# A change to a kernel

A Trainium2 kernel in Tile. Each change is traced through the code before it is run; then its result is given, and at the end why.

## The inputs

From the reference program:

~~~python
D_MODEL = 1024
BATCH = 1
SEQ = 2048
DEPTH = 1
DEC_BATCH = 1
DEC_SEQ = 32
PAST_LEN = 256
CHUNK = 64
N_PREV_CHUNKS = 8
BAND_CHUNKS = N_PREV_CHUNKS + 1
MIX_WIDTH = D_MODEL
A_WIDTH = MIX_WIDTH // 2
A_HEAD_DIM = 64
A_HEADS = A_WIDTH // A_HEAD_DIM
MAX_REL = 128
N_REL = 2 * MAX_REL + 1
B_WIDTH = MIX_WIDTH - A_WIDTH
B_HEAD_DIM = 64
B_HEADS = B_WIDTH // (2 * B_HEAD_DIM)
B_V_DIM = 2 * B_HEAD_DIM
ROPE_THETA = 500000.0
ROPE_DIM = B_HEAD_DIM // 4
EPS = 1e-6
Q_BLOCK = 128
IN_COLS = 4 * A_WIDTH + 4 * B_WIDTH
IN_SPLITS = tuple(int(v) for v in np.cumsum([A_WIDTH] * 4 + [B_WIDTH] * 4)[:-1])
kernel_name = "hybrid_chunkband_diffattn_stream_step"
_drawn_inputs = setup_inputs
def setup_inputs(seed: int = 0) -> dict:
    key = jax.random.key(seed)
    ks = jax.random.split(key, 17)
    a_keep = min(N_PREV_CHUNKS * CHUNK, PAST_LEN)
    nrm = lambda k, shape, sc: jax.random.normal(k, shape, jnp.float32) * sc
    return {
        'x_prompt': nrm(ks[0], (BATCH, SEQ, D_MODEL), 1.0),
        'x_sample': nrm(ks[1], (DEC_BATCH, DEC_SEQ, D_MODEL), 1.0),
        'cache_a_k': nrm(ks[2], (DEPTH, DEC_BATCH, a_keep, A_HEADS, A_HEAD_DIM), 1.0),
        'cache_a_v': nrm(ks[3], (DEPTH, DEC_BATCH, a_keep, A_HEADS, A_HEAD_DIM), 1.0),
        'cache_b_k': nrm(ks[4], (DEPTH, DEC_BATCH, PAST_LEN, B_HEADS, 2, B_HEAD_DIM), 1.0),
        'cache_b_v': nrm(ks[5], (DEPTH, DEC_BATCH, PAST_LEN, B_HEADS, B_V_DIM), 1.0),
        'norm_gain': 1.0 + nrm(ks[6], (DEPTH, D_MODEL), 0.05),
        'w_in': nrm(ks[7], (DEPTH, D_MODEL, IN_COLS), D_MODEL ** -0.5),
        'w_out': nrm(ks[8], (DEPTH, MIX_WIDTH, D_MODEL), MIX_WIDTH ** -0.5),
        'rel_bias': nrm(ks[9], (DEPTH, A_HEADS, N_REL), 0.1),
        'lambda_q1': nrm(ks[10], (DEPTH, B_HEAD_DIM), 0.1),
        'lambda_k1': nrm(ks[11], (DEPTH, B_HEAD_DIM), 0.1),
        'lambda_q2': nrm(ks[12], (DEPTH, B_HEAD_DIM), 0.1),
        'lambda_k2': nrm(ks[13], (DEPTH, B_HEAD_DIM), 0.1),
        'subln_gain': 1.0 + nrm(ks[14], (DEPTH, B_V_DIM), 0.05),
        'final_gain': 1.0 + nrm(ks[15], (D_MODEL,), 0.05),
    }
def setup_inputs(seed=0):
    import zlib
    import numpy as np
    out = dict(_drawn_inputs(seed))
    spreads = {}
    factors = {'rel_bias': 21.615, 'lambda_q1': 8.0, 'subln_gain': 3.574, 'lambda_q2': 3.622}
    for name, (base, spread) in spreads.items():
        noise = np.random.default_rng([zlib.crc32(name.encode()), seed]).standard_normal(out[name].shape)
        drawn = base * np.exp(spread * noise) if base else spread * noise
        out[name] = __import__('jax').numpy.asarray(drawn.astype(out[name].dtype))
    for name, factor in factors.items():
        out[name] = (out[name] * factor).astype(out[name].dtype)
    return out
~~~

## The kernel

This version passes the check below.

~~~python
from contextlib import ExitStack, contextmanager
import concourse.bass as bass
import concourse.tile as tile
from concourse import mybir
from concourse.masks import make_identity
from concourse._compat import with_exitstack
F32 = mybir.dt.float32
F32R = mybir.dt.float32r
AF = mybir.ActivationFunctionType
ALU = mybir.AluOpType
AX = mybir.AxisListType
P = 128
D = 1024
SEQ = 2048
NS = 32
PAST = 256
KT = D // P
NT = SEQ // P
NCH = NT // 2
EPS = 1e-6
LAMBDA_INIT = 0.2
NEG = -1.0e30
BAND = 640
SK = PAST + NS
@with_exitstack
def hybrid_step(
    ctx: ExitStack,
    tc: tile.TileContext,
    x_p: bass.AP,
    x_t: bass.AP,
    x_s: bass.AP,
    cak: bass.AP,
    cav: bass.AP,
    cbk: bass.AP,
    cbv: bass.AP,
    norm_gain: bass.AP,
    w_in: bass.AP,
    w_out: bass.AP,
    bias_p: bass.AP,
    bias_s: bass.AP,
    lams: bass.AP,
    subln: bass.AP,
    final_gain: bass.AP,
    rope_c: bass.AP,
    rope_s: bass.AP,
    y_p: bass.AP,
    y_s: bass.AP,
    akp: bass.AP,
    avp: bass.AP,
    bkp: bass.AP,
    bvp: bass.AP,
    aks: bass.AP,
    avs: bass.AP,
    bks: bass.AP,
    bvs: bass.AP,
):
    nc = tc.nc
    PE, DVE, ACT, POOL, SP = nc.tensor, nc.vector, nc.scalar, nc.gpsimd, nc.sync
    x_pv = x_p.rearrange("b s d -> (b s) d")
    x_sv = x_s.rearrange("b s d -> (b s) d")
    y_pv = y_p.rearrange("b s d -> (b s) d")
    y_sv = y_s.rearrange("b s d -> (b s) d")
    cakv = cak.rearrange("l b s h e -> (l b s) (h e)")
    cavv = cav.rearrange("l b s h e -> (l b s) (h e)")
    cbkv = cbk.rearrange("l b s h m e -> (l b s) (h m e)")
    cbvv = cbv.rearrange("l b s h e -> (l b s) (h e)")
    akpv = akp.rearrange("l b s h e -> (l b s) (h e)")
    avpv = avp.rearrange("l b s h e -> (l b s) (h e)")
    bkpv = bkp.rearrange("l b s h m e -> (l b s) (h m e)")
    bvpv = bvp.rearrange("l b s h e -> (l b s) (h e)")
    aksv = aks.rearrange("l b s h e -> (l b s) (h e)")
    avsv = avs.rearrange("l b s h e -> (l b s) (h e)")
    bksv = bks.rearrange("l b s h m e -> (l b s) (h m e)")
    bvsv = bvs.rearrange("l b s h e -> (l b s) (h e)")
    const = ctx.enter_context(tc.tile_pool(name="const", bufs=1))
    pool = ctx.enter_context(tc.tile_pool(name="work", bufs=2))
    psum = ctx.enter_context(tc.tile_pool(name="ps", bufs=1, space=bass.MemoryType.PSUM))
    dram = ctx.enter_context(tc.tile_pool(name="scratch", bufs=1, space=bass.MemoryType.DRAM))
    @contextmanager
    def ahead(n):
        tc.cur_priority -= n
        yield
        tc.cur_priority += n
    def e_tile(name):
        return pool.tile([P, 512], F32, name=name, tag="e", bufs=16)
    def row_tiles(name):
        return [e_tile(name + "0"), e_tile(name + "1")]
    def st_tile(name, n, bufs=4):
        return pool.tile([P, n], F32, name=name, tag=name, bufs=bufs)
    def s_psum():
        return psum.tile([P, 512], F32, name="s_ps", tag="s", bufs=3)
    def t_psum():
        return psum.tile([P, 512], F32, name="t_ps", tag="t", bufs=2)
    def o_psum():
        return psum.tile([P, 512], F32, name="o_ps", tag="o", bufs=1)
    def z_psum():
        return psum.tile([P, 512], F32, name="z_ps", tag="z", bufs=2)
    ACT.preload_act_table_set("natural_log_exp_and_others")
    ident = const.tile([P, P], F32, name="ident")
    make_identity(nc, ident)
    onesd = const.tile([P, P], F32, name="onesd")
    DVE.memset(onesd, 1.0 / P)
    eps_t = const.tile([P, 1], F32, name="eps_t")
    DVE.memset(eps_t, EPS)
    one_t = const.tile([P, 1], F32, name="one_t")
    DVE.memset(one_t, 1.0)
    ropec = const.tile([P, NT + 1, 16], F32, name="ropec")
    ropes = const.tile([P, NT + 1, 16], F32, name="ropes")
    gcol = const.tile([P, 1], F32, name="gcol")
    nlam = const.tile([P, 1], F32, name="nlam")
    hTs = const.tile([P, KT, 2 * NS], F32R, name="hTs")
    oTs = const.tile([P, KT, 2 * NS], F32R, name="oTs")
    qh = [const.tile([P, 2, 256], F32R, name=f"qh{i}") for i in range(2)]
    ql = [const.tile([P, 2, 256], F32R, name=f"ql{i}") for i in range(2)]
    for t in ql:
        POOL.memset(t[64:128, 0, :].bitcast(F32), 0.0)
        POOL.memset(t[0:64, 1, :].bitcast(F32), 0.0)
    rsd = const.tile([P, NT], F32, name="rsd")
    lamc = const.tile([2 * NS, 1], F32, name="lamc")
    DVE.memset(lamc, 1.0)
    qzs = const.tile([P, 2, NS], F32, name="qzs")
    POOL.memset(qzs, 0.0)
    hT_d = [dram.tile([P, 2, KT, 256], F32R, name=f"hTd{t}", tag=f"hTd{t}") for t in range(NCH)]
    rs_d = [dram.tile([1, 256], F32, name=f"rsd{t}", tag=f"rsd{t}") for t in range(NCH)]
    oT_d = [dram.tile([P, 2, KT, 256], F32R, name=f"oTd{t}", tag=f"oTd{t}") for t in range(NCH)]
    def dma_here(**kw):
        tc.keep_in_program_order(SP.dma_start(**kw))
    def small_loads():
        dma_here(out=ropec, in_=rope_c)
        dma_here(out=ropes, in_=rope_s)
        dma_here(out=gcol, in_=subln)
        DVE.tensor_scalar(gcol, gcol, 1.0 - LAMBDA_INIT, 0.0, ALU.mult, ALU.add)
        lt = e_tile("lt")
        lv = lt[:, 0:256].rearrange("p (a e) -> p a e", a=4)
        dma_here(out=lt[:, 0:256], in_=lams.broadcast_to([P, 256]))
        lp = lt[:, 256:384].rearrange("p (a e) -> p a e", a=2)
        DVE.tensor_tensor(lp, lv[:, 0:4:2, :], lv[:, 1:4:2, :], ALU.mult)
        ls = st_tile("ls", 2, 1)
        DVE.tensor_reduce(ls, lp, AX.X, ALU.add)
        le = st_tile("le", 2, 1)
        ACT.activation(le, ls, AF.Exp)
        DVE.scalar_tensor_tensor(nlam, le[:, 1:2], LAMBDA_INIT, le[:, 0:1], ALU.subtract, ALU.subtract)
        ACT.copy(out=lamc[NS:2 * NS], in_=nlam[NS:2 * NS])
    def raw_w(wsrc, k, ea):
        raw = pool.tile([P, BAND], F32, name="wraw", tag="ea", bufs=4)[:, 0:512] if ea else e_tile("wraw")
        SP.dma_start(out=raw, in_=wsrc[k])
        return raw
    def load_w(wsrc, cur_b, gain=None, tags=(("w", 10),) * KT, raws=None):
        his, los = [], []
        for k in range(KT):
            raw = raw_w(wsrc, k, cur_b) if raws is None else raws[k]
            tag, bufs = tags[k]
            w = pool.tile([P, 2, 512], F32R, name="w", tag=tag, bufs=bufs)
            hi, lo = w[:, 0, :], w[:, 1, :]
            g = 1.0 if gain is None else gain[:, k:k + 1]
            if raws is not None:
                ACT.activation(hi, raw, AF.Copy, scale=g)
                DVE.scalar_tensor_tensor(lo, raw, g, hi.bitcast(F32), ALU.mult, ALU.subtract)
            elif cur_b and gain is not None and k % 2 == 0:
                ACT.activation(hi, raw, AF.Copy, scale=g)
                POOL.tensor_scalar(raw, raw, g, 0.0, ALU.mult, ALU.add)
                POOL.tensor_tensor(lo, raw, hi.bitcast(F32), ALU.subtract)
            else:
                POOL.tensor_scalar(hi, raw, g, 0.0, ALU.mult, ALU.add)
                DVE.scalar_tensor_tensor(lo, raw, g, hi.bitcast(F32), ALU.mult, ALU.subtract)
            his.append(hi)
            los.append(lo)
        return his, los
    def rstd_of(ss, n, rows=P, out=None):
        v = st_tile("rv", 1)
        DVE.tensor_scalar(v[0:rows], ss[0:rows], 1.0 / n, EPS, ALU.mult, ALU.add)
        ln = st_tile("rln", 1, 2)
        ACT.activation(ln[0:rows], v[0:rows], AF.Ln)
        r = st_tile("rr", 1, 2)
        ACT.activation(r[0:rows], ln[0:rows], AF.Exp, scale=-0.5)
        q = st_tile("rq", 1, 2)
        DVE.scalar_tensor_tensor(q[0:rows], r[0:rows], r[0:rows, 0:1], v[0:rows], ALU.mult, ALU.mult)
        DVE.tensor_scalar(q[0:rows], q[0:rows], -0.5, 1.5, ALU.mult, ALU.add)
        r2 = st_tile("rr2", 1) if out is None else out
        DVE.tensor_tensor(r2[0:rows], r[0:rows], q[0:rows], ALU.mult)
        return r2
    def load_x(src, rows):
        xt = row_tiles("xt")
        for j in range(2):
            SP.dma_start(out=xt[j][0:rows], in_=src[:, j * 512:(j + 1) * 512])
        return xt
    def norm_rows(xt, rows):
        junk = e_tile("junk")
        ss = st_tile("ss", 2)
        for j in range(2):
            ACT.activation(junk[0:rows], xt[j][0:rows], AF.Square, accum_out=ss[0:rows, j:j + 1])
        s1 = st_tile("ss1", 1)
        DVE.tensor_tensor(s1[0:rows], ss[0:rows, 0:1], ss[0:rows, 1:2], ALU.add)
        r = rstd_of(s1, D, rows)
        for j in range(2):
            x = xt[j][0:rows]
            POOL.tensor_scalar(x, x, r[0:rows, 0:1], 0.0, ALU.mult, ALU.add)
        return xt
    def ht_tile():
        return pool.tile([P, 2, KT, 256], F32R, name="hT", tag="hT", bufs=2)
    def load_xT(c, js=range(4)):
        xs = [e_tile("xT").rearrange("p (k t) -> p k t", k=2) for _ in js]
        for x, j in zip(xs, js):
            SP.dma_start(out=x, in_=x_t[c, :, 2 * j:2 * j + 2, :])
        return xs
    def load_rows(c):
        return [load_x(x_pv[t * P:(t + 1) * P, :], P) for t in (2 * c, 2 * c + 1)]
    def rb_tile():
        return pool.tile([P, 256], F32, name="rb", tag="rb", bufs=2)
    def row_scales(c, rows):
        for tt in range(2):
            t = 2 * c + tt
            ss = st_tile("ss", 2)
            for j in range(2):
                x = rows[tt][j]
                ACT.activation(x, x, AF.Square, accum_out=ss[:, j:j + 1])
            s1 = st_tile("ss1", 1)
            DVE.tensor_tensor(s1, ss[:, 0:1], ss[:, 1:2], ALU.add)
            rstd_of(s1, D, P, rsd[:, t:t + 1])
        tp = t_psum()
        for tt in range(2):
            t = 2 * c + tt
            PE.transpose(out=tp[:, tt * P:(tt + 1) * P], in_=rsd[:, t:t + 1].broadcast_to([P, P]), identity=ident)
        rb = rb_tile()
        DVE.tensor_copy(out=rb, in_=tp[:, 0:256])
        SP.dma_start(out=rs_d[c], in_=rb[0:1])
        return rb
    def load_scales(c):
        rb = rb_tile()
        SP.dma_start(out=rb, in_=rs_d[c].broadcast_to([P, 256]))
        return rb
    def make_hT(c, loaded):
        xs, rows = loaded
        with ahead(250):
            hT = ht_tile()
            for j, xv in enumerate(xs):
                ks = slice(2 * j, 2 * j + 2)
                ACT.copy(out=hT[:, 0, ks, :], in_=xv)
                POOL.tensor_tensor(hT[:, 1, ks, :], xv, hT[:, 0, ks, :].bitcast(F32), ALU.subtract)
            rb = row_scales(c, rows)
            SP.dma_start(out=hT_d[c].bitcast(F32), in_=hT.bitcast(F32))
        return hT, rb
    def make_hTs():
        h = norm_rows(load_x(x_sv, NS), NS)
        tp = t_psum()
        for k in range(KT):
            j = k % 4
            PE.transpose(out=tp[:, k * NS:(k + 1) * NS], in_=h[k // 4][0:NS, j * P:(j + 1) * P], identity=ident[0:NS, 0:NS])
        tv = tp[:, 0:KT * NS].rearrange("p (k t) -> p k t", k=KT)
        ACT.copy(out=hTs[:, :, 0:NS], in_=tv)
        DVE.tensor_tensor(hTs[:, :, NS:2 * NS], tv, hTs[:, :, 0:NS].bitcast(F32), ALU.subtract)
    def load_T(src):
        hT = ht_tile()
        SP.dma_start(out=hT[:, 0].bitcast(F32), in_=src[:, 0].bitcast(F32))
        SP.dma_start(out=hT[:, 1].bitcast(F32), in_=src[:, 1].bitcast(F32))
        return hT
    def project(hT, tt, W, zp, cols):
        his, los = W
        ts = slice(tt * P, (tt + 1) * P)
        for k in range(KT):
            PE.matmul(zp, hT[:, 0, k, ts], his[k][:, cols], start=(k == 0), stop=False)
            PE.matmul(zp, hT[:, 0, k, ts], los[k][:, cols], start=False, stop=False)
            PE.matmul(zp, hT[:, 1, k, ts], his[k][:, cols], start=False, stop=(k == KT - 1))
    def project_T(hT, W, zp, cols):
        his, los = W
        for k in range(KT):
            PE.matmul(zp, his[k][:, cols], hT[:, 0, k, :], start=(k == 0), stop=False)
            PE.matmul(zp, his[k][:, cols], hT[:, 1, k, :], start=False, stop=False)
            PE.matmul(zp, los[k][:, cols], hT[:, 0, k, :], start=False, stop=(k == KT - 1))
    def project_s(T, W, zp):
        his, los = W
        for k in range(KT):
            PE.matmul(zp[0:2 * NS], T[:, k, :], his[k], start=(k == 0), stop=False)
            PE.matmul(zp[0:2 * NS], T[:, k, :], los[k], start=False, stop=(k == KT - 1))
    def rope(zv, ct, st, rows, n):
        ta = pool.tile([P, 2, 4, 16], F32, name="ropet", tag="ropet", bufs=1)
        tb = pool.tile([P, 2, 4, 16], F32, name="ropeu", tag="ropeu", bufs=1)
        tav, tbv = ta[0:rows, 0:n], tb[0:rows, 0:n]
        sh = [rows, n, 4, 16]
        DVE.tensor_tensor(tav, zv[:, :, :, 0:16], ct.unsqueeze(2).broadcast_to(sh), ALU.mult)
        sh = [rows, n, 4, 8]
        DVE.tensor_tensor(tbv[:, :, :, 0:8], zv[:, :, :, 8:16], st[:, :, 0:8].unsqueeze(2).broadcast_to(sh), ALU.mult)
        DVE.tensor_tensor(tbv[:, :, :, 8:16], zv[:, :, :, 0:8], st[:, :, 8:16].unsqueeze(2).broadcast_to(sh), ALU.mult)
        DVE.tensor_tensor(zv[:, :, :, 0:16], tav, tbv, ALU.add)
    def silu(g, rows, n, by=None):
        gt_full = pool.tile([P, 256], F32, name="gate", tag="gate", bufs=3)
        ga_full = pool.tile([P, 256], F32, name="gabs", tag="gabs", bufs=2)
        gt, ga = gt_full[0:rows, 0:n], ga_full[0:rows, 0:n]
        if by is None:
            DVE.tensor_copy(out=gt, in_=g)
        else:
            DVE.tensor_tensor(gt, g, by, ALU.mult)
        ACT.activation(ga, gt, AF.Abs)
        ACT.activation(ga, ga, AF.Exp, scale=-1.0)
        ACT.activation(ga, ga, AF.Ln, bias=one_t[0:rows])
        DVE.scalar_tensor_tensor(ga, gt, 0.0, ga, ALU.min, ALU.subtract)
        ACT.activation(ga, ga, AF.Exp)
        POOL.tensor_tensor(gt, gt, ga, ALU.mult)
        return gt_full
    parity = [0]
    def chunk_qkv(u, isB, c, hR, W, kss, vts):
        hT, rb = hR
        z = pool.tile([P, 2, 384], F32, name="z", tag="z", bufs=2)
        z0 = 0 if isB else 128
        for tt in range(2):
            zp = z_psum()
            project(hT, tt, W, zp[:, z0:384], slice(z0, 384))
            ACT.activation(z[:, tt, z0:384], zp[:, z0:384], AF.Copy, scale=rsd[:, 2 * c + tt:2 * c + tt + 1])
        if not isB:
            qp = z_psum()
            project_T(hT, W, qp[:, 0:256], slice(0, 128))
            DVE.tensor_tensor(qp[:, 0:256], qp[:, 0:256], rb, ALU.mult)
        i = u % 4
        if isB:
            zr = z[:, :, 0:256].rearrange("p t (g e) -> p t g e", g=4)
            rope(zr, ropec[:, 2 * c:2 * c + 2, :], ropes[:, 2 * c:2 * c + 2, :], P, 2)
        for tt in range(2):
            t = 2 * c + tt
            if isB:
                SP.dma_start(out=bkpv[t * P:(t + 1) * P, i * P:(i + 1) * P], in_=z[:, tt, 128:256])
                SP.dma_start(out=bvpv[t * P:(t + 1) * P, i * P:(i + 1) * P], in_=z[:, tt, 256:384])
            elif t >= 12:
                r0 = (t - 12) * P
                SP.dma_start(out=akpv[r0:r0 + P, i * P:(i + 1) * P], in_=z[:, tt, 128:256])
                SP.dma_start(out=avpv[r0:r0 + P, i * P:(i + 1) * P], in_=z[:, tt, 256:384])
        with ahead(150):
            tp = t_psum()
            for tt in range(2):
                PE.transpose(out=tp[:, tt * P:(tt + 1) * P], in_=z[:, tt, 128:256], identity=ident)
                if isB:
                    PE.transpose(out=tp[:, 256 + tt * P:256 + (tt + 1) * P], in_=z[:, tt, 0:128], identity=ident)
            if c % 2 == 0:
                kss.append(pool.tile([P, 2, 512], F32R, name="ks", tag="ks", bufs=5))
            ks = kss[c // 2][:, :, (c % 2) * 256:(c % 2 + 1) * 256]
            tk = tp[:, 0:256]
            tq = tp[:, 256:512] if isB else qp[:, 0:256]
            par = parity[0]
            parity[0] ^= 1
            QH, QL = qh[par], ql[par]
            lo_, hi_ = slice(0, 64), slice(64, 128)
            ACT.copy(out=ks[lo_, 0, :], in_=tk[lo_])
            ACT.copy(out=ks[hi_, 1, :], in_=tk[hi_])
            DVE.tensor_tensor(ks[hi_, 0, :], tk[lo_], ks[lo_, 0, :].bitcast(F32), ALU.subtract)
            DVE.tensor_tensor(ks[lo_, 1, :], tk[hi_], ks[hi_, 1, :].bitcast(F32), ALU.subtract)
            ACT.activation(QH[lo_, 0, :], tq[lo_], AF.Copy, scale=0.125)
            ACT.activation(QH[hi_, 0, :], tq[lo_], AF.Copy, scale=0.125)
            ACT.activation(QH[lo_, 1, :], tq[hi_], AF.Copy, scale=0.125)
            ACT.activation(QH[hi_, 1, :], tq[hi_], AF.Copy, scale=0.125)
            DVE.scalar_tensor_tensor(QL[lo_, 0, :], tq[lo_], 0.125, QH[lo_, 0, :].bitcast(F32), ALU.mult, ALU.subtract)
            DVE.scalar_tensor_tensor(QL[hi_, 1, :], tq[hi_], 0.125, QH[hi_, 1, :].bitcast(F32), ALU.mult, ALU.subtract)
        yield QH, QL
        with ahead(-30):
            gp = z_psum()
            project_T(hT, W, gp[:, 0:256], slice(384, 512))
        if c % 2 == 0:
            vtt = pool.tile([P, 4, 2, P], F32R, name="vt", tag="vt", bufs=5)
            vts.append(vtt[:, 0:2])
            vts.append(vtt[:, 2:4])
        vt = vts[c]
        zv = z[:, :, 256:384]
        if isB:
            vh, vl = vt[:, :, 0, :], vt[:, :, 1, :]
            POOL.tensor_scalar(vh, zv, 1.0, 0.0, ALU.mult, ALU.add)
            POOL.tensor_tensor(vl, zv, vh.bitcast(F32), ALU.subtract)
        else:
            for m in range(2):
                src = zv[:, :, 64 * m:64 * m + 64]
                vh = vt[:, :, m, 64 * m:64 * m + 64]
                vl = vt[:, :, m, 64 - 64 * m:128 - 64 * m]
                POOL.tensor_scalar(vh, src, 1.0, 0.0, ALU.mult, ALU.add)
                DVE.tensor_tensor(vl, src, vh.bitcast(F32), ALU.subtract)
        gate = silu(gp[:, 0:256], P, 256, rb)
        yield gate
    def qk(sp, QH, QL, ks, m, tt, k0, k1):
        if k1 - k0 == 1:
            if k0 % 2:
                k0 -= 1
            else:
                k1 += 1
        qs = slice(tt * P, (tt + 1) * P)
        w = (k1 - k0) * P
        kc = slice(k0 * P, k1 * P)
        PE.matmul(sp[:, 0:w], QH[:, m, qs], ks[:, m, kc], start=True, stop=False)
        PE.matmul(sp[:, 0:w], QL[:, m, qs], ks[:, m, kc], start=False, stop=True)
        return k0
    def split_p(blocks, kind):
        ph = pool.tile([P, 4, P], F32R, name="ph", tag="ph", bufs=2)
        pl = pool.tile([P, 4, P], F32R, name="pl", tag="pl", bufs=2)
        tp = t_psum()
        for i, b in enumerate(blocks):
            PE.transpose(out=tp[:, i * P:(i + 1) * P], in_=b, identity=ident)
        n = len(blocks)
        tv = tp[:, 0:n * P].rearrange("p (b t) -> p b t", b=n)
        hv, lv = ph[:, 0:n, :], pl[:, 0:n, :]
        ACT.copy(out=hv, in_=tv)
        DVE.tensor_tensor(lv, tv, hv.bitcast(F32), ALU.subtract)
        cut = {"full": 2, "diag": 2, "first": 1}[kind]
        return [(t[:, 0:cut, :], t[:, cut:n, :]) for t in (ph, pl)]
    def emit_pv(ops, first, last, prio):
        wide = [k for k, o in enumerate(ops) if o[0].shape[1] == 256]
        a, z = wide[0], wide[-1]
        seq = [a] + [k for k in range(len(ops)) if k != a and k != z] + [z]
        for n, k in enumerate(seq):
            o, v, p = ops[k]
            with ahead(prio):
                PE.matmul(o, v, p, start=(first and n == 0), stop=(last and n == len(seq) - 1))
    def cols_of(kind, kk):
        return slice(128, 256) if (kind, kk) == ("diag", 1) else slice(0, 128) if (kind, kk) == ("first", 0) else slice(0, 256)
    def finish_o(u, c, gate, o_src, isB):
        og = pool.tile([P, 256], F32, name="og", tag="og", bufs=2)
        POOL.tensor_tensor(og, o_src, gate, ALU.mult)
        oT = pool.tile([P, 2, 256], F32R, name="oT", tag="oT", bufs=1)
        ACT.copy(out=oT[:, 0, :], in_=og)
        POOL.tensor_tensor(oT[:, 1, :], og, oT[:, 0, :].bitcast(F32), ALU.subtract)
        SP.dma_start(out=oT_d[c][:, :, u, :].bitcast(F32), in_=oT.bitcast(F32))
    def subnorm(ob, n, src=None):
        sq = pool.tile([P, 256], F32, name="sq", tag="sq", bufs=1)
        op, vp = ob[:, 0:n] if src is None else src, ob[:, 256:256 + n]
        ACT.activation(sq[:, 0:n], op, AF.Square)
        PE.matmul(vp, onesd, sq[:, 0:n], start=True, stop=True)
        rs = pool.tile([P, 256], F32, name="rs", tag="rs", bufs=1)
        ACT.activation(rs[:, 0:n], vp, AF.Ln, bias=eps_t)
        ACT.activation(rs[:, 0:n], rs[:, 0:n], AF.Exp, scale=-0.5)
        on = pool.tile([P, 256], F32, name="on", tag="on", bufs=1)
        DVE.scalar_tensor_tensor(on[:, 0:n], op, gcol[:, 0:1], rs[:, 0:n], ALU.mult, ALU.mult)
        return on
    def softmax_diff(nb, nmx, sm, rows=P):
        a = st_tile("da", 8, 3)
        av = a.rearrange("p (m b) -> p m b", m=2)[0:rows, :, 0:nb]
        r = st_tile("dr", 2)
        if nb == 1:
            DVE.reciprocal(av, sm)
            DVE.tensor_scalar(av[:, 1], av[:, 1], nlam[0:rows, 0:1], 0.0, ALU.mult, ALU.add)
            return av
        nm = st_tile("dn", 2)
        DVE.tensor_reduce(nm[0:rows], nmx, AX.X, ALU.min)
        f = st_tile("df", 8)
        fv = f.rearrange("p (m b) -> p m b", m=2)[0:rows, :, 0:nb]
        DVE.tensor_tensor(fv, nm[0:rows].unsqueeze(2).broadcast_to([rows, 2, nb]), nmx, ALU.subtract)
        ACT.activation(fv, fv, AF.Exp)
        fs = st_tile("dfs", 8)
        fsv = fs.rearrange("p (m b) -> p m b", m=2)[0:rows, :, 0:nb]
        DVE.tensor_tensor(fsv, fv, sm, ALU.mult)
        DVE.tensor_reduce(r[0:rows], fsv, AX.X, ALU.add)
        DVE.reciprocal(r[0:rows], r[0:rows])
        DVE.tensor_scalar(r[0:rows, 1:2], r[0:rows, 1:2], nlam[0:rows, 0:1], 0.0, ALU.mult, ALU.add)
        DVE.tensor_tensor(av, fv, r[0:rows].unsqueeze(2).broadcast_to([rows, 2, nb]), ALU.mult)
        return av
    def attn_b(u, c, kss, vts, QH, QL):
        kss = list(kss)
        attn = []
        vts = list(vts)
        for tt in range(2):
            t = 2 * c + tt
            nk = (t + 1) * P
            nb = (nk + 511) // 512
            nmx = st_tile("nmx", 8, 3).rearrange("p (m b) -> p m b", m=2)
            sm = st_tile("sm", 8, 3).rearrange("p (m b) -> p m b", m=2)
            es = []
            for b in range(nb):
                w = min(512, nk - b * 512)
                eb = []
                for m in range(2):
                    sp = s_psum()
                    qk(sp, QH, QL, kss[b], m, tt, 0, w // P)
                    if b == nb - 1:
                        DVE.memset(sp[0:64, w - 64:w], NEG)
                    DVE.tensor_reduce(nmx[:, m, b:b + 1], sp[:, 0:w], AX.X, ALU.max, negate=True)
                    e = e_tile("e")
                    ACT.activation(e[:, 0:w], sp[:, 0:w], AF.Exp, bias=nmx[:, m, b:b + 1], accum_out=sm[:, m, b:b + 1])
                    eb.append(e)
                es.append((eb, w))
            av = softmax_diff(nb, nmx[:, :, 0:nb], sm[:, :, 0:nb])
            row = []
            for b, (eb, w) in enumerate(es):
                POOL.tensor_scalar(eb[0][:, 0:w], eb[0][:, 0:w], av[:, 0, b:b + 1], 0.0, ALU.mult, ALU.add)
                if b in (1, 3):
                    ACT.activation(eb[1][:, 0:w], eb[1][:, 0:w], AF.Copy, scale=av[:, 1, b:b + 1])
                    POOL.tensor_tensor(eb[1][:, 0:w], eb[1][:, 0:w], eb[0][:, 0:w], ALU.add)
                else:
                    DVE.scalar_tensor_tensor(eb[1][:, 0:w], eb[1][:, 0:w], av[:, 1, b:b + 1], eb[0][:, 0:w], ALU.mult, ALU.add)
                row.append(eb[1])
            attn.append(row)
        gate, vtc = yield
        vts = vts[:c] + [vtc]
        def blk(tt, kt):
            return attn[tt][kt // 4][:, (kt % 4) * P:(kt % 4 + 1) * P]
        op = o_psum()
        for kp in range(c + 1):
            k0, k1 = 2 * kp, 2 * kp + 1
            kind = "full" if kp < c else "diag"
            if kp < c:
                pts = split_p([blk(0, k0), blk(1, k0), blk(0, k1), blk(1, k1)], kind)
            else:
                pts = split_p([blk(0, k0), blk(1, k0), blk(1, k1)], kind)
            new = []
            for kk in range(2):
                o = op[:, cols_of(kind, kk)]
                vh, vl = vts[kp][:, kk, 0, :], vts[kp][:, kk, 1, :]
                new += [(o, vh, pts[0][kk]), (o, vl, pts[0][kk]), (o, vh, pts[1][kk])]
            emit_pv(new, kp == 0, kp == c, -250)
        on = subnorm(op, 256)
        finish_o(u, c, gate, on, True)
    def attn_a(u, c, kss, vts, QH, QL, bias):
        c0 = max(0, c - 2)
        kss, vts = list(kss), list(vts)
        rows = {}
        for m in range(2):
            for tt in range(2):
                t = 2 * c + tt
                k0 = max(0, t - 4)
                w = (t - k0 + 1) * P
                with ahead(-250):
                    nmx = st_tile("nma", 1, 6)
                    e = pool.tile([P, BAND], F32, name="ea", tag="ea", bufs=4)
                    ev = e[:, 0:w]
                    mx = None
                    for j in range(k0 // 4, t // 4 + 1):
                        ka, kb = max(k0, 4 * j), min(t + 1, 4 * j + 4)
                        sp = s_psum()
                        kf = qk(sp, QH, QL, kss[j], m, tt, ka - 4 * j, kb - 4 * j)
                        wd, es, bs, ss = (kb - ka) * P, (ka - k0) * P, (ka - t + 4) * P, (ka - 4 * j - kf) * P
                        m2 = st_tile("mxa", 1, 8)
                        DVE.tensor_tensor_reduce(e[:, es:es + wd], sp[:, ss:ss + wd], bias[:, m, bs:bs + wd], 1.0,
                                                 NEG if mx is None else mx, ALU.add, ALU.max, m2)
                        mx = m2
                    DVE.tensor_scalar(nmx, mx, -1.0, 0.0, ALU.mult, ALU.add)
                    sm = st_tile("sma", 1, 6)
                    ACT.activation(ev, ev, AF.Exp, bias=nmx, accum_out=sm)
                    DVE.reciprocal(sm, sm)
                    POOL.tensor_scalar(ev, ev, sm[:, 0:1], 0.0, ALU.mult, ALU.add)
                rows[m, tt] = (e, k0)
        gate, vtc = yield
        vts = vts[:c] + [vtc]
        op = o_psum()
        for m in range(2):
            def blk(tt, kt):
                e, k0 = rows[m, tt]
                return e[:, (kt - k0) * P:(kt - k0 + 1) * P]
            oc = slice(m * 256, (m + 1) * 256)
            for cc in range(c0, c + 1):
                k0, k1 = 2 * cc, 2 * cc + 1
                kind = "diag" if cc == c else "first" if cc == c - 2 else "full"
                if cc == c:
                    pts = split_p([blk(0, k0), blk(1, k0), blk(1, k1)], "diag")
                elif cc == c - 2:
                    pts = split_p([blk(0, k0), blk(0, k1), blk(1, k1)], "first")
                else:
                    pts = split_p([blk(0, k0), blk(1, k0), blk(0, k1), blk(1, k1)], "full")
                new = []
                for kk in range(2):
                    cs = cols_of(kind, kk)
                    o = op[:, m * 256 + cs.start:m * 256 + cs.stop]
                    v = vts[cc][:, kk, m, :]
                    new += [(o, v, pts[0][kk]), (o, v, pts[1][kk])]
                emit_pv(new, cc == c0, cc == c, -30)
        ot = pool.tile([P, 256], F32, name="on", tag="on", bufs=1)
        lo_, hi_ = slice(0, 64), slice(64, 128)
        ACT.copy(out=ot[lo_], in_=op[hi_, 0:256])
        ACT.copy(out=ot[hi_], in_=op[lo_, 256:512])
        DVE.tensor_tensor(ot[lo_], op[lo_, 0:256], ot[lo_], ALU.add)
        DVE.tensor_tensor(ot[hi_], op[hi_, 256:512], ot[hi_], ALU.add)
        finish_o(u, c, gate, ot, False)
    def sample_unit(u, isB, W):
        i = u % 4
        cols = slice(i * P, (i + 1) * P)
        ck, cv = (cbkv, cbvv) if isB else (cakv, cavv)
        zp = z_psum()
        project_s(hTs, W, zp)
        zs = pool.tile([P, 512], F32, name="zs", tag="zs", bufs=1)
        ACT.copy(out=zs[0:NS], in_=zp[NS:2 * NS])
        DVE.tensor_tensor(zs[0:NS], zp[0:NS], zs[0:NS], ALU.add)
        if isB:
            rope(zs[0:NS, 0:256].rearrange("p (t g e) -> p t g e", t=1, g=4), ropec[0:NS, NT:NT + 1, :], ropes[0:NS, NT:NT + 1, :], NS, 1)
            SP.dma_start(out=bksv[:, cols], in_=zs[0:NS, 128:256])
            SP.dma_start(out=bvsv[:, cols], in_=zs[0:NS, 256:384])
        else:
            SP.dma_start(out=aksv[PAST - NS:PAST, cols], in_=zs[0:NS, 128:256])
            SP.dma_start(out=avsv[PAST - NS:PAST, cols], in_=zs[0:NS, 256:384])
        gate = silu(zs[0:NS, 384:512], NS, P)
        yield
        kv = e_tile("kvs").rearrange("p (a t e) -> p a t e", a=2, t=2)
        SP.dma_start(out=kv[:, 0], in_=ck[:, cols].rearrange("(t p) e -> p t e", p=P))
        SP.dma_start(out=kv[:, 1], in_=cv[:, cols].rearrange("(t p) e -> p t e", p=P))
        R = 2 * NS
        if not isB:
            bsm = e_tile("bsm")
            for m in range(2):
                SP.dma_start(out=bsm[m * NS:(m + 1) * NS, 0:SK], in_=bias_s[:, 2 * i + m, :])
        tp = t_psum()
        for j in range(2):
            PE.transpose(out=tp[:, j * P:(j + 1) * P], in_=kv[:, 0, j, :], identity=ident)
        PE.transpose(out=tp[:, 256:288], in_=zs[0:NS, 128:256], identity=ident[0:NS, 0:NS])
        PE.transpose(out=tp[:, 288:320], in_=zs[0:NS, 0:128], identity=ident[0:NS, 0:NS])
        PE.transpose(out=tp[:, 320:352], in_=gate[0:NS, 0:P], identity=ident[0:NS, 0:NS])
        kT = e_tile("kTs")
        ACT.copy(out=kT[:, 0:SK], in_=tp[:, 0:SK])
        ACT.copy(out=kT[:, SK:SK + NS], in_=tp[:, 320:352])
        ACT.activation(qzs[0:64, 0, :], tp[0:64, 288:320], AF.Copy, scale=0.125)
        ACT.activation(qzs[64:128, 1, :], tp[64:128, 288:320], AF.Copy, scale=0.125)
        sp = s_psum()
        PE.matmul(sp[0:R, 0:SK], qzs.rearrange("p m t -> p (m t)"), kT[:, 0:SK], start=True, stop=True)
        e = e_tile("es")
        ev = e[0:R, 0:SK]
        src = sp[0:R, 0:SK]
        if not isB:
            DVE.tensor_tensor(ev, src, bsm[0:R, 0:SK], ALU.add)
            src = ev
        nm = st_tile("rv", 1)
        sm = st_tile("ss1", 1)
        DVE.tensor_reduce(nm[0:R], src, AX.X, ALU.max, negate=True)
        ACT.activation(ev, src, AF.Exp, bias=nm[0:R], accum_out=sm[0:R])
        DVE.reciprocal(sm[0:R], sm[0:R])
        if isB:
            DVE.tensor_tensor(sm[0:R], sm[0:R], lamc, ALU.mult)
        POOL.tensor_scalar(ev, ev, sm[0:R, 0:1], 0.0, ALU.mult, ALU.add)
        op = o_psum()
        tp2 = t_psum()
        for j in range(3):
            w = min(P, SK - j * P)
            PE.transpose(out=tp2[0:w, j * R:(j + 1) * R], in_=e[0:R, j * P:j * P + w], identity=ident[0:R, 0:R])
        pT = e_tile("pTs")
        ACT.copy(out=pT[:, 0:2 * R], in_=tp2[:, 0:2 * R])
        ACT.copy(out=pT[0:NS, 2 * R:3 * R], in_=tp2[0:NS, 2 * R:3 * R])
        for j in range(3):
            rhs = pT[:, j * R:(j + 1) * R]
            if j < 2:
                PE.matmul(op[:, 0:R], kv[:, 1, j, :], rhs, start=(j == 0), stop=False)
            else:
                PE.matmul(op[:, 0:R], zs[0:NS, 256:384], rhs[0:NS], start=False, stop=True)
        og = pool.tile([P, 256], F32, name="og", tag="og", bufs=2)
        gT = kT[:, SK:SK + NS]
        if isB:
            ACT.copy(out=og[:, NS:R], in_=op[:, NS:R])
            DVE.tensor_tensor(og[:, 0:NS], op[:, 0:NS], og[:, NS:R], ALU.add)
            on = subnorm(op, NS, og[:, 0:NS])
            DVE.tensor_tensor(og[:, 0:NS], on[:, 0:NS], gT, ALU.mult)
        else:
            DVE.tensor_tensor(og[0:64, 0:NS], op[0:64, 0:NS], gT[0:64], ALU.mult)
            DVE.tensor_tensor(og[64:128, 0:NS], op[64:128, NS:2 * NS], gT[64:128], ALU.mult)
        ACT.copy(out=oTs[:, u, 0:NS], in_=og[:, 0:NS])
        DVE.tensor_tensor(oTs[:, u, NS:2 * NS], og[:, 0:NS], oTs[:, u, 0:NS].bitcast(F32), ALU.subtract)
    ngain = const.tile([P, KT], F32, name="ngain")
    with ahead(1100):
        SP.dma_start(out=ngain, in_=norm_gain)
    order = [0, 4, 5, 1, 6, 2, 7, 3]
    pend = None
    pend_s = None
    def finish(gen, late):
        try:
            gen.send(late)
        except StopIteration:
            pass
    steps = [(n, c) for n in range(len(order)) for c in range(NCH)]
    wsrc = w_in[order[0] // 4, order[0] % 4]
    xs0, raws = [], []
    with ahead(1000):
        for j in range(4):
            xs0 += load_xT(0, (j,))
            raws += [raw_w(wsrc, k, k < 4) for k in (2 * j, 2 * j + 1)]
    def get_hT(i):
        if i >= len(steps):
            return None
        n, c = steps[i]
        if n == 0:
            hT = make_hT(c, xts.pop(c))
            return hT
        return load_T(hT_d[c]), load_scales(c)
    xts = {0: (xs0, load_rows(0))}
    with ahead(250):
        Ws = {0: load_w(wsrc, True, ngain, raws=raws)}
    hTn = get_hT(0)
    xts[1] = load_xT(1), load_rows(1)
    for i, (n, c) in enumerate(steps):
        u = order[n]
        isB = u >= 4
        W = Ws[n]
        if c == 0:
            kss, vts = [], []
        nu = order[n + 1] if n + 1 < len(order) else 4
        if (c == 3 and nu < 4) or i == 0:
            lu = u if i == 0 else nu
            bias = pool.tile([P, 2, BAND], F32, name="bias", tag="bias", bufs=1)
            dma_here(out=bias, in_=bias_p[:, 2 * lu:2 * lu + 2, :])
            POOL.memset(bias[0:64, :, BAND - 64:BAND], NEG)
            POOL.memset(bias[64:128, :, 0:64], NEG)
        qkv = chunk_qkv(u, isB, c, hTn, W, kss, vts)
        QH, QL = next(qkv)
        gate = None
        if n == 0 and c + 2 < NCH:
            xts[c + 2] = load_xT(c + 2), load_rows(c + 2)
        hTn = get_hT(i + 1)
        if n == 0 and c == 1:
            small_loads()
        if n == 1 and c == 1:
            dma_here(out=aksv[0:PAST - NS, :], in_=cakv[NS:PAST, :])
            dma_here(out=avsv[0:PAST - NS, :], in_=cavv[NS:PAST, :])
        if n == 0 and c == NCH - 3:
            make_hTs()
        if c == NCH - 1 and n + 1 < len(order):
            v = order[n + 1]
            Ws[n + 1] = load_w(w_in[v // 4, v % 4], isB, ngain)
        prev = pend
        pend = attn_b(u, c, kss, vts, QH, QL) if isB else attn_a(u, c, kss, vts, QH, QL, bias)
        next(pend)
        late = (next(qkv), vts[c])
        if prev:
            finish(prev, plate)
        plate = late
        mid = n > 0 and not isB
        if c == 0 or (mid and c == 4):
            for _ in pend_s or ():
                pass
        if c == (2 if mid else NCH - 2):
            pend_s = sample_unit(u, isB, W)
            next(pend_s)
    W0 = load_w(w_out[0], order[-1] >= 4)
    W1 = load_w(w_out[1], order[-1] >= 4, None, (("ks", 5),) * 4 + (("vt", 5),) * 4)
    finish(pend, late)
    fg = row_tiles("fg")
    for j in range(2):
        SP.dma_start(out=fg[j], in_=final_gain[:, j * 512:(j + 1) * 512].broadcast_to([P, 512]))
    oT = None
    for t in range(NT + 1):
        rows = P if t < NT else NS
        yt = row_tiles("y")
        if t < NT and t % 2 == 0:
            oT = load_T(oT_d[t // 2])
        ss = st_tile("ss", 2)
        for half, W in enumerate((W0, W1)):
            cs = slice(half * 512, (half + 1) * 512)
            y = yt[half][0:rows]
            SP.dma_start(out=y, in_=x_pv[t * P:(t + 1) * P, cs] if t < NT else x_sv[:, cs])
            zp = z_psum()
            if t < NT:
                project(oT, t % 2, W, zp, slice(0, 512))
            else:
                project_s(oTs, W, zp)
                ys = e_tile("ys")
                ACT.copy(out=ys[0:NS], in_=zp[NS:2 * NS])
                DVE.tensor_tensor(y, y, ys[0:NS], ALU.add)
            DVE.tensor_tensor(y, zp[0:rows], y, ALU.add)
            sq = e_tile("sqf")
            ACT.activation(sq[0:rows], y, AF.Square, accum_out=ss[0:rows, half:half + 1])
        s1 = st_tile("ss1", 1)
        DVE.tensor_tensor(s1[0:rows], ss[0:rows, 0:1], ss[0:rows, 1:2], ALU.add)
        r = rstd_of(s1, D, rows)
        dst = y_pv[t * P:(t + 1) * P, :] if t < NT else y_sv
        for half in range(2):
            cs = slice(half * 512, (half + 1) * 512)
            y = yt[half][0:rows]
            DVE.scalar_tensor_tensor(y, y, r[0:rows, 0:1], fg[half][0:rows], ALU.mult, ALU.mult)
            SP.dma_start(out=dst[:, cs], in_=y)
_INS = ['x_prompt', 'x_t', 'x_sample', 'cache_a_k', 'cache_a_v', 'cache_b_k', 'cache_b_v', 'norm_gain', 'w_in', 'w_out',
        'bias_p', 'bias_s', 'lams', 'subln', 'final_gain', 'rope_c', 'rope_s']
_OUTS = [((1, 2048, 1024), 'float32'), ((1, 32, 1024), 'float32'),
         ((1, 1, 512, 8, 64), 'float32'), ((1, 1, 512, 8, 64), 'float32'),
         ((1, 1, 2048, 4, 2, 64), 'float32'), ((1, 1, 2048, 4, 128), 'float32'),
         ((1, 1, 256, 8, 64), 'float32'), ((1, 1, 256, 8, 64), 'float32'),
         ((1, 1, 32, 4, 2, 64), 'float32'), ((1, 1, 32, 4, 128), 'float32')]
def _layout(inputs):
    import numpy as np
    a = {k: np.asarray(v) for k, v in inputs.items()}
    w = a['w_in'][0].reshape(KT, P, 2, 4, 4, P)
    r = {k: a[k] for k in ('x_prompt', 'x_sample', 'cache_a_k', 'cache_a_v', 'cache_b_k', 'cache_b_v', 'norm_gain')}
    r['x_t'] = a['x_prompt'][0].reshape(NCH, 256, KT, P).transpose(0, 3, 2, 1)
    r['w_in'] = w.transpose(2, 4, 0, 1, 3, 5).reshape(2, 4, KT, P, 512)
    r['w_out'] = a['w_out'][0].reshape(KT, P, 2, 512).transpose(2, 0, 1, 3)
    rb = a['rel_bias'][0]
    idx = np.clip(np.arange(P)[:, None] + 512 - np.arange(BAND)[None, :], -128, 128) + 128
    r['bias_p'] = rb[:, idx].transpose(1, 0, 2)
    idx = np.clip(PAST + np.arange(NS)[:, None] - np.arange(SK)[None, :], -128, 128) + 128
    r['bias_s'] = rb[:, idx].transpose(1, 0, 2)
    r['lams'] = np.concatenate([a['lambda_q1'], a['lambda_k1'], a['lambda_q2'], a['lambda_k2']], axis=1)
    r['subln'] = a['subln_gain'].reshape(P, 1)
    r['norm_gain'] = a['norm_gain'].reshape(KT, P).T
    r['final_gain'] = a['final_gain'].reshape(1, D)
    inv = (500000.0 ** (-np.arange(0, 16, 2) / 16)).astype(np.float32)
    pos = np.zeros((NT + 1, P), np.float32)
    pos[:NT] = np.arange(SEQ).reshape(NT, P)
    pos[NT, :NS] = PAST + np.arange(NS)
    ang = (pos[:, :, None] * inv).astype(np.float64)
    c, s = np.cos(ang).astype(np.float32), np.sin(ang).astype(np.float32)
    r['rope_c'] = np.concatenate([c, c], axis=2).transpose(1, 0, 2)
    r['rope_s'] = np.concatenate([-s, s], axis=2).transpose(1, 0, 2)
    return r
def kernel(**inputs):
    import numpy as _np
    import concourse.bacc as _bacc
    import concourse.tile as _tile
    from concourse import mybir as _mybir
    from concourse.bass_utils import run_bass_kernel_spmd as _run
    laid = _layout(inputs)
    nc = _bacc.Bacc("TRN2", target_bir_lowering=False, num_devices=1)
    arrays, args = {}, []
    for name in _INS:
        a = _np.ascontiguousarray(laid[name])
        arrays[f"in_{name}_dram"] = a
        args.append(nc.dram_tensor(f"in_{name}_dram", a.shape, _mybir.dt.from_np(a.dtype), kind="ExternalInput").ap())
    for i, (shape, dtype) in enumerate(_OUTS):
        dt = _mybir.dt.from_np(_np.dtype(dtype))
        args.append(nc.dram_tensor(f"out_{i}_dram", shape, dt, kind="ExternalOutput").ap())
    with _tile.TileContext(nc, schedule_with_timeline_sim=True) as tc:
        hybrid_step(tc, *args)
    r = _run(nc, [arrays], core_ids=[0])
    return tuple(r.results[0][f"out_{i}_dram"] for i in range(len(_OUTS)))
~~~

## The check

Each version is built for the chip and then run in the instruction-level simulator with its race detector on. The run must end, and the outputs must be finite and agree with the reference within bounds. A version can fail by a data race, a semaphore race, a deadlock, NaN or inf, wrong values, a read of memory that it has not written, or a refusal by the build. The simulator fills memory that was never written with NaN and refuses most reads of bytes that still belong to an earlier tile. Tile gives a tile its slot at its first write; tiles of one tag take their slots in the order in which the code first writes them, while other ready work may be reordered; a deadlock over slots is found when the kernel is built. The race detector takes semaphore waits and drains, with what follows from them, as order. Queue order serves between TensorE's matmuls and transposes, except in the row-tile case below; on another engine it does not order a compute instruction's write after an earlier compute instruction's read, whatever the distance. It also counts as data races, when nothing orders them, two engines on one PSUM bank and 32-partition quadrant, reads included; two matmuls from different row tiles of one tiling mode into one bank and quadrant; and two Pool instructions in which different Q7 cores both read or both write the same 16 partitions, the cores being counted from each operand's start partition. A wait on an engine's compute instruction covers its earlier compute instructions. Most reads of SBUF or PSUM bytes last written under another tensor's name are refused, padding included.

## Change 1, to the kernel above

~~~diff
--- before.py
+++ after.py
@@ -643,7 +643,7 @@
     ngain = const.tile([P, KT], F32, name="ngain")
     with ahead(1100):
         SP.dma_start(out=ngain, in_=norm_gain)
-    order = [0, 4, 5, 1, 6, 2, 7, 3]
+    order = [0, 4, 1, 5, 2, 6, 3, 7]
     pend = None
     pend_s = None
     def finish(gen, late):
~~~

### Trace

1. One hunk. `order` goes from `[0, 4, 5, 1, 6, 2, 7, 3]` to `[0, 4, 1, 5, 2, 6, 3, 7]`. No shape, tag or bank is edited. It feeds `u`, `isB`, `nu`, the first `wsrc`, the `Ws[n + 1]` loads, `mid`, and `order[-1] >= 4` in the two `w_out` loads. Units below 4 are A, the others B: the old sequence is A B B A B A B A, the new one A B A B A B A B.

2. Does the `bias` tile (tag `bias`, bufs 1) still hold the right unit? It is loaded when `(c == 3 and nu < 4) or i == 0`.
   - At i = 0, `lu` = 0.
   - At n=1 (u=4), c=3, `nu` = 1; at n=3 it is 2; at n=5 it is 3.
   - At n=7, `nu` defaults to 4 and nothing loads.

   Each load falls inside a B unit, after `next(pend)` of the preceding A unit's c=7 has emitted every `bias[:, m, ...]` read. One slot therefore serves, and the dependency on those DVE reads orders the reload.

3. Do the weight loads fit? At c=7, `load_w(..., isB, ngain)` picks tag `ea` for raws under B and `e` under A. A to B and B to A both occurred in the old sequence, so the same two branches are taken, and the B to B case disappears. `Ws[n + 1]` asks for 8 `w` slots out of 10. Six wait for the current unit's last projections, which `next(qkv)` and `late = (next(qkv), vts[c])` emit without needing a new `w` slot.

4. After the loop, `order[-1] >= 4` is now true, so both `w_out` loads take raws from `ea` (4 slots). No A tile is live there: unit 3 ended one unit earlier. `W1` takes four `ks` and four `vt` slots of 5 each. Unit 7 holds four `vt` tiles, and `attn_b` at c=7 reads all of them in `finish(pend, late)`, coded after `W1`. Can this close a cycle? That finish first-writes only `t`, `o`, `ph`, `pl`, `sq`, `rs`, `on`, `og` and `oT` tiles; its `e` rows were written by `next(pend)`. None waits on `vt`, `ks` or `ea`. The PV matmuls can proceed and free `vt`, so no slot cycle is found.

5. The sample units are generators with two halves. The first half runs at `c == (2 if mid else NCH - 2)`, through `next(pend_s)`, and stops at `yield`. The second half is drained only by `if c == 0 or (mid and c == 4)`.
   - n=0, u=0: `mid` false, created at c=6, drained at n=1, c=0.
   - n=1, u=4: created at c=6, drained at n=2, c=0.
   - n=2, u=1: `mid` true, drain at c=0 belongs to u=4; created at c=2, drained at c=4.
   - n=6, u=3: created at c=2, drained at c=4.
   - n=7, u=7: `mid` false; c=0 finds an exhausted generator; created at c=6. c=7 does not drain, and no n=8 exists.

6. Is u=7 resumed after the loop? The lines there are the `W0` and `W1` loads, `finish(pend, late)`, the `fg` loads, and the output loop. `finish` receives `pend`, the `attn_b` generator, not `pend_s`. The old sequence ended with u=3 under `mid`, which drained at c=4 in its own unit.

7. What is lost? Before `yield` come `zs`, the `bksv` and `bvsv` stores and the gate, so the cache rows of u=7 are still written. After it come the attention and `ACT.copy(out=oTs[:, u, 0:NS], ...)` with the DVE write of `oTs[:, u, NS:2 * NS]`. These are the only writers of `oTs`, and there is no memset of it. `oTs[:, 7, :]`, 64 fp32 values or 256 bytes in each of 128 partitions, thus has no writer.

8. Who reads it? At t = NT, `project_s(oTs, W, zp)` runs k = 0..7; at k=7 `PE.matmul(zp[0:2 * NS], T[:, k, :], his[k], ...)` takes those bytes as an operand, in both halves. `oTs` comes from `const`, held to the end, and its slices 0 to 6 were written, so the tile has a slot while slice 7 keeps the simulator's NaN fill. If the read went through, NaN would enter all 512 columns of `zp` and reach `y_s`.

9. The forecast is failure on every schedule: a missing write, not an ordering matter. The first event is TensorE's read of never-written `oTs[:, 7, :]`; NaN in the sample output is its consequence and the nearest alternative label. The bias, weight and slot questions closed.

Verdict before the run: it reads memory that it has not written, or goes out of bounds (chance of passing: 3 in 100).

### Result

The version read memory that it had not written, or went out of bounds.

~~~text
RuntimeError: Attempt to read data for sbuf tensor oTs_83 (id: 15) accessed memory that's uninitialized
~~~

## Trying a fix

Steps 5 to 8 found this fault: the message's `oTs_83` is the `const` tile `oTs`, whose slice 7 has no writer because `pend_s` of u=7 is never resumed. The repair resumes it after `finish(pend, late)`, the order that the loop itself uses, before the output loop reads `oTs`.

~~~diff
--- before.py
+++ after.py
@@ -718,4 +718,6 @@
     W1 = load_w(w_out[1], order[-1] >= 4, None, (("ks", 5),) * 4 + (("vt", 5),) * 4)
     finish(pend, late)
+    for _ in pend_s:
+        pass
     fg = row_tiles("fg")
     for j in range(2):
~~~

The resumed half writes `oTs[:, 7, 0:NS]` and `oTs[:, 7, NS:2 * NS]`, so all eight slices have writers before `project_s(oTs, W, zp)`. It adds four `e` tiles out of 16, after the last attention's rows, and asks for no `vt`, `ks` or `ea` slot on which `W1` waits. The remaining risk is a slot cycle or an access pairing in the new tail, where `w_out` raws now pass through `ea`; it looks small. Chance of passing: 90 in 100.

The patched version passed the check.

The run confirms that resuming the generator gives slice 7 its writers and that the new tail builds without a slot deadlock; the patched version was not run on a chip. The patch cures the fault: unit 7's sample attention is now computed, and the new `order` stays whole. It adds no ordering primitive. A drain at c = `NCH - 1` of the last unit, after its `next(pend_s)`, would be another place; no run tried it.

## Why change 1 failed

The rule is the code's own: a generator stopped at its bare `yield` emits its second half only when something resumes it, and the drain condition needs a later `c == 0` or, under `mid`, `c == 4`. Before the change the last unit was an A unit, so its own c=4 did that.

A chip would be harmed too (not run): unit 7's sample attention is never computed, so `y_s` would be built in part from leftover bytes, those of slice 7.

The trace in hindsight. Step 5 decided it, listing the create and drain points of five of the eight units; steps 6 to 8 correctly carried that to the unwritten slice and its reader.

One step is false in part. Step 2 says "Each load falls inside a B unit", but the load at `i == 0` falls in unit 0, an A unit; only those at n=1, 3 and 5 fall in B units. The conclusion on the single `bias` slot is unaffected, since that load has no earlier user.

The result settles step 9's doubt between the refused read and NaN. The weight and slot questions of steps 3 and 4 are settled by the patched version, which passes with those loads unchanged.

To carry over. When a change reorders units handled by generators that are resumed only by later loop trips, check that the last unit's generator is still drained before the code after the loop reads what its second half writes.
